# A change to a kernel

A Trainium2 kernel in raw Bass. Each change is traced through the code before it is run; then its result is given, and at the end why.

## The inputs

From the reference program:

~~~python
D_MODEL = 1024
BATCH = 1
SEQ = 256
DEPTH = 2
MEM_LEN = 256
GRID_W = 64
CHUNK = 128
Q_BLOCK = 128
EPS = 1e-6
GM_GROUPS = 4
GM_GROUP_DIM = 128
GM_WIDTH = GM_GROUPS * GM_GROUP_DIM
HEAD_DIM = 64
N_Q_HEADS = 8
N_KV_HEADS = 2
Q_PER_KV = N_Q_HEADS // N_KV_HEADS
ATT_WIDTH = N_Q_HEADS * HEAD_DIM
KV_WIDTH = N_KV_HEADS * HEAD_DIM
ROPE_THETA = 10000.0
MIX_WIDTH = GM_WIDTH + ATT_WIDTH
IN_WIDTH = 2 * GM_WIDTH + ATT_WIDTH + 2 * KV_WIDTH
SPLITS = (GM_WIDTH, 2 * GM_WIDTH, 2 * GM_WIDTH + ATT_WIDTH, 2 * GM_WIDTH + ATT_WIDTH + KV_WIDTH)
X_HEADS = 4
X_HEAD_DIM = D_MODEL // X_HEADS
N_EXPERTS = 16
EC_FACTOR = 2
EXPERT_FF = 1024
SB_HEADS = 4
DIL_HEADS = 4
HGRN_HEADS = 4
HGRN_DK = 128
HGRN_DV = 128
SB_WIDTH = SB_HEADS * HEAD_DIM
DIL_WIDTH = DIL_HEADS * HEAD_DIM
HGRN_WIDTH = HGRN_HEADS * HGRN_DV
HGRN_KDIM = HGRN_HEADS * HGRN_DK
MIX_WIDTH_2 = SB_WIDTH + DIL_WIDTH + HGRN_WIDTH
IN_WIDTH_2 = 3 * SB_WIDTH + 3 * DIL_WIDTH + 2 * HGRN_KDIM + 2 * HGRN_WIDTH
def setup_inputs(seed=0):
    out = dict(first_inputs(seed))
    for name, value in second_inputs(seed + 1).items():
        if name != "x":
            out[name + "_2"] = value
    return out
def setup_inputs(seed=0):
    import zlib
    import numpy as np
    out = dict(_drawn_inputs(seed))
    spreads = {}
    factors = {'xattn_norm_g': 5.376,
     'mem_norm_g': 3.352,
     'q_norm_g_2': 8.0,
     'k_norm_g_2': 8.0,
     'hgrn_norm_g_2': 6.237,
     'hgrn_lb_logits_2': 8.0}
    for name, (base, spread) in spreads.items():
        noise = np.random.default_rng([zlib.crc32(name.encode()), seed]).standard_normal(out[name].shape)
        drawn = base * np.exp(spread * noise) if base else spread * noise
        out[name] = jnp.asarray(drawn.astype(out[name].dtype))
    for name, factor in factors.items():
        out[name] = (out[name] * factor).astype(out[name].dtype)
    return out
~~~

## The kernel

This version passes the check below. Parts that the changes do not touch are left out, as marked.

~~~python
from contextlib import ExitStack
import numpy as np
import concourse.bass as bass
from concourse import mybir
F32 = mybir.dt.float32
U32 = mybir.dt.uint32
ALU = mybir.AluOpType
ACT = mybir.ActivationFunctionType
AX = mybir.AxisListType
P = 128
D = 1024
KT = D // P
S = 256
HALVES = S // P
LAYERS = 2
EPS = 1e-6
GM = 512
HD = 64
QH, KVH = 8, 2
XH, XD = 4, 256
NE, FF = 16, 1024
CAP = 2 * S // NE
GROUP = P // CAP
GROUPS = NE // GROUP
DFF = 2816
NMOD = 9
HH, HK = 4, 128
LB_FLOOR = 1e-30
NEG = -1e30
SLOTS = 4
CHUNK = 512
FFC = [min(CHUNK, DFF - c) for c in range(0, DFF, CHUNK)]
FKT = DFF // P
DOWN = [(k, min(KT, FKT - k)) for k in range(0, FKT, KT)]
LEVELS = 8
CONSTS = {}
def constant_table():
    parts, at = [], 0
    def put(name, a):
        nonlocal at
        a = np.asarray(a, np.float32).reshape(P, -1)
        CONSTS[name] = (at, a.shape[1])
        parts.append(a)
        at += a.shape[1]
# ... lines 45 to 47 left out
    put("iota", np.tile(np.arange(CAP), (P, NE)))
# ... lines 49 to 112 left out
    def done(self, l, name, g=0):
        part, i = self.step[name]
        return self.step0 + l * self.steps + i + 1 + (g * self.group_steps if part == 1 else 0)
    def slot(self, name):
        return self.position[name] % SLOTS
    def landings(self, l, name, g=0):
        p = self.position[name]
        k = sum(q % SLOTS == p % SLOTS for q in range(p))
        per_group = self.group_tiles // SLOTS if self.parts[1] else 0
        return 16 * (self.tile0[p % SLOTS] + l * self.slot_uses[p % SLOTS] + k + 1 + g * per_group)
    def slot_free(self, l, name, g=0):
        p = self.position[name]
        part = self.tiles[p][1]
        if part == 1 and p - SLOTS < self.n_head:
            return self.done(l, self.tiles[p - SLOTS + self.group_tiles][0], g - 1)
        if p >= SLOTS:
            return self.done(l, self.tiles[p - SLOTS][0], g)
        last = max(q for q in range(self.n_tiles) if q % SLOTS == p % SLOTS)
        if self.parts[1]:
            return self.done(l - 1, self.tiles[last - (GROUPS - 1) * self.group_tiles][0], GROUPS - 1)
        return self.done(l - 1, self.tiles[last][0])
    def pair(self, name):
        return self.result[name][1]
    def free(self, l, name, g=0):
        part, q, i = self.result[name]
        return 2 + 2 * (self.pair0[q] + l * self.uses[q] + i + (g * self.group_uses[q] if part == 1 else 0))
def mod_items(m):
    return [(f"m{m}_0", 1, 1), (f"m{m}_1", 0, 1)]
def head_one():
    def tiles(*names):
        return [(n, 1, 1) for n in names]
    def plain(*names):
        return [(n, 1, 0) for n in names]
    new = plain("T0a", "T0b") + tiles("in_q", "in_kv", "in_v", "in_u") + plain("ws", "qT", "kT", "S0", "S1", "mix")
# ... lines 147 to 153 left out
SPARE = 3
N_ROWS = 8
N_SMALL = 9
def group_one():
    items = [("gather", 1, 0)]
    for k in range(KT):
        items += [(f"g{k}", k == 0, 1), (f"u{k}", k == 0, 1)]
    items += [("midT", 1, 0)]
    items += [(f"d{k}", k == 0, 1) for k in range(KT)]
    items += [(f"spare{i}", i < 3, 0) for i in range(SPARE)]
    return items
def ffn_items(f, mods):
    mods, items = list(mods), []
    for c in range(len(FFC)):
        items += [(f"{f}g{c}", 1, 1), (f"{f}u{c}", 1, 1)]
        for m in [mods.pop(0)] if mods else []:
            items += mod_items(m) + [(f"mb{m}", 1, 0)]
    for n in range(D // CHUNK):
        items += [(f"{f}d{n}_{i}", i == 0, 1) for i in range(len(DOWN))]
    return items
def head_two():
    def tiles(*names):
        return [(n, 1, 1) for n in names]
    def plain(*names):
        return [(n, 1, 0) for n in names]
# ... lines 179 to 186 left out
def place(j):
    return 2 * (j % 2) + j // 2
STEP0 = 512
def two_blocks(nc: bass.Bass, w, out):
# ... lines 191 to 196 left out
    with ExitStack() as ctx:
        def sb(name, shape):
            return ctx.enter_context(nc.sbuf_tensor(name, shape, F32))
        def sem(name):
            return ctx.enter_context(nc.semaphore(name))
        n_const = sum(n for _, n in CONSTS.values())
        consts = sb("consts", [P, n_const])
        def const(name, *dims):
            a, n = CONSTS[name]
            ap = consts[:, a:a + n]
            if len(dims) == 2:
                ap = ap.rearrange("p (a b) -> p a b", a=dims[0])
            return ap
# ... lines 210 to 212 left out
        xn = sb("xn", [P, HALVES, D])
# ... lines 214 to 216 left out
        vectors = sb("vectors", [P, 96])
        g_mem, g_mix, g_xa, g_ffn, g_br, b_s, lbl, cT = (
            vectors[:, a:b] for a, b in ((0, 8), (8, 24), (24, 40), (40, 56), (56, 72), (72, 80), (80, 88), (88, 96)))
# ... lines 220 to 241 left out
        def cut(at, *dims):
            n = int(np.prod(dims))
            ap = work[:, at:at + n]
            if len(dims) == 2:
                return ap.rearrange("p (a b) -> p a b", a=dims[0])
            if len(dims) == 3:
                return ap.rearrange("p (a b c) -> p a b c", a=dims[0], b=dims[1])
            return ap
        memT = gate_b[:, 0:2, :].rearrange("p a b -> p (a b)").rearrange("p (k s) -> p k s", k=KT)
# ... lines 251 to 282 left out
        ps = [ctx.enter_context(nc.psum_tensor(f"ps{q}", [P, 2, CHUNK], F32)) for q in range(4)]
        load_i, load_c, load_x, load_m, load_r, load_p, stored = (
            sem(n) for n in ("load_i", "load_c", "load_x", "load_m", "load_r", "load_p", "stored"))
# ... lines 286 to 288 left out
        ss_ready, rstd_ready, xn_ready, x_ready = (sem(n) for n in ("ss_ready", "rstd_ready", "xn_ready", "x_ready"))
# ... lines 290 to 294 left out
        sm = {n: sem(n) for n in names}
        begin = ones_order
        def mcol_of(l, m, k, n=1):
            return mcol[:, bass.ds((l * NMOD + m) * KT + k, n)]
        block = ctx.enter_context(nc.Block())
        def read_out(eng, order, l, *names, g=0):
            for name in names:
                eng.wait_ge(pair_free[order.pair(name)], order.free(l, name, g) + 2)
        def finished(eng, order, l, name, g=0):
            eng.wait_ge(pe_step, order.done(l, name, g))
        @block.sync
        def _(sp):
            sp.dma_start(consts[:, 0:2 * P], w["consts"][:, 0:2 * P]).then_inc(load_i, 16)
            sp.dma_start(xn[:, :, :], w["mem"][0].rearrange("(h p) d -> p h d", p=P)).then_inc(load_m, 16)
            sp.dma_start(x[:, :, :], w["x"][0].rearrange("(h p) d -> p h d", p=P)).then_inc(load_x, 16)
            sp.wait_ge(load_r, 16 * N_ROWS)
            def tile(order, l, name, src, g=0):
                slot, cols = order.slot(name), src.shape[2]
                sp.wait_ge(pe_step, order.slot_free(l, name, g))
                sp.dma_start(ring[:, slot, 0:src.shape[1] * cols].rearrange("p (k n) -> p k n", n=cols),
                             src).then_inc(landed[slot], 16)
            def columns(name, l, c0, n, k0=0, nk=KT):
                return w[name][bass.ds(l, 1), k0 * P:(k0 + nk) * P, c0:c0 + n].rearrange("l (k p) n -> p (l k) n", p=P)
            def first_columns(name, l):
                rows_ = w[name].rearrange("l k n -> (l k) n")
                return rows_[bass.ds(l * D, D), 0:CHUNK].rearrange("(k p) n -> p k n", p=P)
            def mod_tiles(order, l, m):
                for i in range(2):
                    tile(order, l, f"m{m}_{i}", columns("w_mod_2", l, m * D + i * CHUNK, CHUNK))
# ... lines 324 to 340 left out
                    def experts(name, k):
                        return w[name][bass.ds(l, 1), bass.ds(g * GROUP, GROUP), k * P:(k + 1) * P, :].rearrange(
                            "l e p n -> p (l e) n")
# ... lines 344 to 348 left out
            def ffn_tiles(l, f, name, mods):
                mods = list(mods)
                for c, n in enumerate(FFC):
                    tile(two, l, f"{f}g{c}", columns(name + "_w_gate_2", l, c * CHUNK, n))
                    tile(two, l, f"{f}u{c}", columns(name + "_w_up_2", l, c * CHUNK, n))
                    if mods:
                        mod_tiles(two, l, mods.pop(0))
                for n in range(D // CHUNK):
                    for i, (k0, nk) in enumerate(DOWN):
                        tile(two, l, f"{f}d{n}_{i}", columns(name + "_w_down_2", l, n * CHUNK, CHUNK, k0, nk))
            with sp.Fori(0, LAYERS) as l:
# ... lines 360 to 364 left out
                ffn_tiles(l, "B", "ffn2", (8,))
            sp.wait_ge(x_ready, 8 + 3 * LAYERS)
            sp.dma_start(out[0].rearrange("(h p) d -> p h d", p=P), x[:, :, :]).then_inc(stored, 16)
            sp.wait_ge(stored, 16)
        @block.tensor
        def _(pe):
# ... lines 371 to 373 left out
            def result(order, l, name, g=0):
                pe.wait_ge(pair_free[order.pair(name)], order.free(l, name, g))
                return ps[order.pair(name)]
            def weights(order, l, name, cols=CHUNK, g=0, nk=KT):
                pe.wait_ge(landed[order.slot(name)], order.landings(l, name, g))
                return ring[:, order.slot(name), 0:nk * cols].rearrange("p (k n) -> p k n", n=cols)
            def step(ins, n=1):
                ins.then_inc(pe_step, n)
            def transposes(order, l, name, pieces, width=P, g=0):
                ps_ = result(order, l, name, g)
                for src, m, bank, col in pieces:
                    rows = src.shape[0]
                    last = pe.transpose(ps_[0:m, bank, col:col + rows], src, ident[0:rows, 0:rows])
                step(last)
            def rows_to_hT(order, l, ab, src=xn):
                for i in range(2):
                    transposes(order, l, ab[i], [
                        (src[:, h, (4 * i + 2 * b + kk) * P:(4 * i + 2 * b + kk + 1) * P], P, b, kk * S + h * P)
                        for b in range(2) for kk in range(2) for h in range(HALVES)])
            def by_token(order, l, name, aT, cols=CHUNK, first=True):
                w_, ps_ = weights(order, l, name, cols), result(order, l, name)
                for h in range(HALVES):
                    for k in range(KT):
                        last = pe.matmul(ps_[:, h, 0:cols], aT[:, k, h * P:(h + 1) * P], w_[:, k, :],
                                         start=(k == 0), stop=(k == KT - 1))
                step(last)
            def by_feature(order, l, name, aT, cols=CHUNK):
                w_, ps_ = weights(order, l, name, cols), result(order, l, name)
                for b in range(cols // P):
                    for k in range(KT):
                        last = pe.matmul(ps_[:, b // 2, (b % 2) * S:(b % 2 + 1) * S], w_[:, k, b * P:(b + 1) * P],
                                         aT[:, k, :], start=(k == 0), stop=(k == KT - 1))
                step(last)
            def mod(order, l, m):
                for i in range(2):
                    w_ = weights(order, l, f"m{m}_{i}")
                    ps_ = result(order, l, f"m{m}_0") if i == 0 else ps_
                    for r in range(2):
                        for j in range(4):
                            k = 4 * r + j
                            last = pe.matmul(ps_[32 * j:32 * j + 32, i, :], c32[:, k, :], w_[:, k, :],
                                             start=(r == 0), stop=(r == 1))
                    step(last)
# ... lines 417 to 443 left out
            with pe.Fori(0, LAYERS) as l:
                def norm_T(j, ab):
                    pe.wait_ge(xn_ready, 2 * (1 + 3 * l + j) + 2)
                    rows_to_hT(one, l, ab)
                    read_out(pe, one, l, *ab)
# ... lines 449 to 458 left out
                def att_scores(b):
                    h, hg = b // 2, b % 2
                    if b == 0:
                        read_out(pe, one, l, "qT", "kT")
                    ps_ = result(one, l, f"S{b}")
                    for j in range(4):
                        hd, at = 4 * hg + j, HD * (j % 2)
                        last = pe.matmul(ps_[:, j % 2, (j // 2) * S:(j // 2 + 1) * S],
                                         qkT[at:at + HD, hd // 2, h * P:(h + 1) * P],
                                         qkT[at:at + HD, 4 + hd // 4, :], start=True, stop=True)
                    step(last)
                def att_turn(b):
                    read_out(pe, one, l, f"S{b}")
                    transposes(one, l, f"P{b}", [(pr[:, b % 2, j * S + t * P:j * S + (t + 1) * P], P, j // 2, (j % 2) * S + t * P)
                                                 for j in range(4) for t in range(2)])
                def att_values(b):
                    hg = b % 2
                    read_out(pe, one, l, f"P{b}", *(["in_kv"] if b == 0 else []))
                    ps_ = result(one, l, f"V{b}")
                    for j in range(4):
                        for t in range(2):
                            last = pe.matmul(ps_[:, 0, j * HD:(j + 1) * HD],
                                             pTr[:, b % 2, j * S + t * P:j * S + (t + 1) * P],
                                             vv[:, t, hg * HD:(hg + 1) * HD], start=(t == 0), stop=(t == 1))
                    step(last)
# ... lines 484 to 505 left out
                att_values(3)
                by_token(one, l, "xv1", memT)
                pe.wait_ge(sm["merged"], l + 1)
                rows_to_hT(one, l, ("Ma", "Mb"))
# ... lines 510 to 573 left out
                with pe.Fori(0, GROUPS) as g:
                    ps_ = result(one, l, "gather", g)
                    for k in range(KT):
                        for h in range(HALVES):
                            last = pe.matmul(ps_[:, k // 4, (k % 4) * P:(k % 4 + 1) * P], xn[:, h, k * P:(k + 1) * P],
                                             sel[:, h, bass.ds(g * P, P)], start=(h == 0), stop=(h == 1))
                    step(last)
                    read_out(pe, one, l, "gather", g=g)
                    def experts(name, k, ps_, lhs, more=1):
                        w_ = weights(one, l, name, FF, g, GROUP)
                        for n in range(FF // CHUNK):
                            for e in range(GROUP):
                                last = pe.matmul(ps_[e * CAP:(e + 1) * CAP, n, :], lhs[:, k, e * CAP:(e + 1) * CAP],
                                                 w_[:, e, n * CHUNK:(n + 1) * CHUNK],
                                                 start=(k == 0), stop=(k == KT - 1))
                        step(last, more)
# ... lines 590 to 610 left out
            with pe.Fori(0, LAYERS) as l:
                def norm_T2(j, ab):
                    pe.wait_ge(xn_ready, 2 * (8 + 3 * l + j) + 2)
                    rows_to_hT(two, l, ab)
                    read_out(pe, two, l, *ab)
                def ffn(f, j, mods):
# ... lines 617 to 624 left out
                    for n in range(D // CHUNK):
                        for i, (k0, nk) in enumerate(DOWN):
# ... lines 627 to 635 left out
                            step(last)
                norm_T2(0, ("T0a", "T0b"))
                ffn("A", 0, (2, 5))
                norm_T2(1, ("T1a", "T1b"))
                decay = const("decay_sum", LEVELS + 1, P)
                def decays(i):
                    ps_ = result(two, l, f"HE{i}")
                    for j in range(HH):
                        for h in range(HALVES):
                            m = i if i < LEVELS - 1 else i + h
                            last = pe.matmul(ps_[:, j // 2, (j % 2) * S + h * P:(j % 2) * S + (h + 1) * P],
                                             lfn[:, h, j * HK:(j + 1) * HK], decay[:, m, :], start=True, stop=True)
                    step(last)
# ... lines 649 to 663 left out
                def dilated_out(h):
                    pe.wait_ge(sm["dp_ready"], 2 * l + h + 1)
                    transposes(two, l, f"DP{h}", [(dp[:, h, j * S + t * P:j * S + (t + 1) * P], P, j // 2, (j % 2) * S + t * P)
                                                  for j in range(4) for t in range(2)])
                    read_out(pe, two, l, f"DP{h}", *(["in_kdvd"] if h == 0 else []))
                    ps_ = result(two, l, f"DV{h}")
                    for i in range(4):
                        j = place(i)
                        for t in range(2):
                            last = pe.matmul(ps_[:, 0, i * HD:(i + 1) * HD], dpT[:, h, i * S + t * P:i * S + (t + 1) * P],
                                             va_vd[:, t, 256 + j * HD:256 + (j + 1) * HD], start=(t == 0), stop=(t == 1))
                    step(last)
# ... lines 676 to 775 left out
        def _(act):
# ... lines 777 to 787 left out
                (g_v, w["gm_v_norm_g"].partition_broadcast(P)),
                (w_s, w["gm_w_s"].rearrange("l g i j -> i (l g) j").rearrange("i (l g) j -> i l g j", l=LAYERS)),
                (router, w["w_router"].rearrange("l (k p) e -> p (l k) e", p=P)),
                (g_final, w["final_norm_g"].partition_broadcast(P)),
                (g_q2[:, :, :], w["q_norm_g_2"].partition_broadcast(P)),
                (g_k2[:, :, :], w["k_norm_g_2"].partition_broadcast(P)),
                (g_h[:, :, :], w["hgrn_norm_g_2"].partition_broadcast(P)),
            ]
            assert len(small_loads) == N_SMALL
            act.dma_start(consts[:, 2 * P:], w["consts"][:, 2 * P:]).then_inc(load_c, 16)
            for dst, src in small_loads:
                if len(dst.shape) == 3 and len(src.shape) == 4:
                    dst = dst.rearrange("p l (g j) -> p l g j", g=4)
                act.dma_start(dst, src, allow_slow_non_contiguous=True).then_inc(load_p, 16)
            def squares(r, src, scratch):
                for h in range(HALVES):
                    last = act.activation(scratch[:, h, :], src[:, h, :], ACT.Square, scale=D ** -0.5,
                                          accum_out=ss[:, h:h + 1])
                last.then_inc(ss_ready, 1)
            def copy(order, l, name, dst, src, func=ACT.Copy, after=None, n=2, g=0, **kw):
                finished(act, order, l, after or name, g)
                act.activation(dst, src(ps[order.pair(name)]), func, **kw).then_inc(pair_free[order.pair(name)], n)
            def flat(p):
                return p[:, :, :].rearrange("p a b -> p (a b)")
            def second_bank(order, l, name, dst, after=None, g=0):
                copy(order, l, name, dst, lambda p: p[:, 1, :], after=after, n=1, g=g)
            def hT_bank(order, l, ab, scale, bias=None, dst=hT):
                for i in range(2):
                    finished(act, order, l, ab[i])
                    p = ps[order.pair(ab[i])]
                    for kk in range(2):
                        k = 4 * i + 2 + kk
                        if bias is None:
                            last = act.activation(dst[:, k, :], p[:, 1, kk * S:(kk + 1) * S], ACT.Copy, scale=scale(k))
                        else:
                            last = act.activation(dst[:, k, :], p[:, 1, kk * S:(kk + 1) * S], ACT.Identity,
                                                  scale=scale(k), bias=bias(k))
                    last.then_inc(pair_free[order.pair(ab[i])], 1)
            def exps(order, l, name, b, dst):
                scale = {"S": HD ** -0.5, "X": XD ** -0.5}[name[0]]
                p = flat(ps[order.pair(name)])
                for j in range(4):
                    last = act.activation(dst[:, j * S:(j + 1) * S], p[:, j * S:(j + 1) * S], ACT.Exp,
                                          bias=nmax[:, b, j:j + 1], scale=scale, accum_out=ssum[:, b, j:j + 1])
                last.then_inc(pair_free[order.pair(name)], 2)
            act.wait_ge(load_m, 16)
            squares(0, xn, cut(0, HALVES, D))
            read_out(act, begin, 0, "G")
            hT_bank(begin, 0, ("T0a", "T0b"), lambda k: g_mem[:, k:k + 1], dst=memT)
            act.wait_ge(sm["c_silu"], 1)
            act.activation(c32[:, :, 0:1].rearrange("p k o -> p (k o)"), cT[:, :], ACT.Silu).then_inc(sm["c_ready"], 1)
            act.wait_ge(sm["lb_exp"], 1)
            act.activation(lbl[:, :], lbl[:, :], ACT.Exp).then_inc(sm["lb_sum"], 1)
            act.wait_ge(sm["lb_root"], 1)
            act.activation(lb_ln[:, :], lb_ln[:, :], ACT.Ln)
            act.activation(lb_ln1m[:, :], lb_1m[:, :], ACT.Ln).then_inc(sm["lb_log"], 1)
            def load_biases(l, order, last):
                finished(act, order, l - 1, last)
                act.dma_start(bm_now[:, :], w["b_mod_2"][bass.ds(l, 1), :].rearrange("l (u n) -> (l u) n", n=CHUNK)).then_inc(
                    sm["bm_ready"], 16)
            def mod(order, l, m, before):
                if before is not None:
                    finished(act, order, l, f"mb{before}")
                copy(order, l, f"m{m}_0", part[:, :, :], lambda p: p[:, :, :], after=f"m{m}_1")
            with act.Fori(0, LAYERS) as l:
                def norm(j, ab, gain, m=None, before=None):
                    act.wait_ge(x_ready, 1 + 3 * l + j)
                    squares(1 + 3 * l + j, x, xn)
                    if m is not None:
                        mod(one, l, m, before)
                    hT_bank(one, l, ab, lambda k: gain[:, bass.ds(l * KT + k, 1)])
                norm(0, ("T0a", "T0b"), g_mix)
                load_biases(l, one, "mb7")
                copy(one, l, "in_q", qk[:, :, 0:512], lambda p: p[:, :, :])
                finished(act, one, l, "in_kv")
                p = ps[one.pair("in_kv")]
                act.activation(qk[:, :, 512:640], p[:, :, 0:P], ACT.Copy)
                act.activation(vv[:, :, :], p[:, :, P:2 * P], ACT.Copy).then_inc(pair_free[one.pair("in_kv")], 2)
                copy(one, l, "in_v", vg[:, :, :], lambda p: p[:, :, :], ACT.Gelu_apprx_tanh)
                copy(one, l, "in_u", ug[:, :, :], lambda p: p[:, :, :], ACT.Gelu_apprx_tanh)
                copy(one, l, "ws", w_s_now, lambda p: p[:, 0, :])
                second_bank(one, l, "qT", qkT[:, 2:4, :].rearrange("p a b -> p (a b)"))
                copy(one, l, "kT", qkT[:, 4:6, :].rearrange("p a b -> p (a b)"), lambda p: p[:, 0, :])
                def keys(i):
                    copy(one, l, f"xk{i}", kxT[:, 4 * i:4 * i + 4, :].rearrange("p k s -> p (k s)"), flat)
                def values(i):
                    copy(one, l, f"xv{i}", vx[:, :, i * 512:(i + 1) * 512], lambda p: p[:, :, :])
                def att_exp(b):
                    act.wait_ge(sm["smax_ready"], 4 * l + b + 1)
                    exps(one, l, f"S{b}", b, pr[:, b % 2, :])
                def att_turn(b):
                    second_bank(one, l, f"P{b}", pTr[:, b % 2, 512:1024])
                att_exp(0)
                att_exp(1)
                keys(0)
                att_turn(0)
                att_exp(2)
                keys(1)
# ... lines 886 to 890 left out
                values(1)
                hT_bank(one, l, ("Ma", "Mb"), lambda k: g_br[:, bass.ds(l * KT + k, 1)])
                norm(1, ("T1a", "T1b"), g_xa, 0)
                for i in range(2):
# ... lines 895 to 899 left out
                for h in range(HALVES):
                    copy(one, l, f"XP{h}", pxT[:, 2:4, :, h * P:(h + 1) * P],
                         lambda p: p[:, 1, :].rearrange("p (j t q) -> p j t q", j=2, t=2), n=1)
                for i in range(2):
                    second_bank(one, l, ("XOa", "XOb")[i], oxT[:, 4 * i + 2:4 * i + 4, :].rearrange("p a b -> p (a b)"))
# ... lines 905 to 908 left out
                for h in range(HALVES):
                    last = act.activation(aff[:, h, :], p[:, 0, h * NE:(h + 1) * NE], ACT.Exp,
                                          bias=nmax[:, 0, h:h + 1], accum_out=ssum[:, 0, h:h + 1])
                last.then_inc(pair_free[one.pair("route")], 2)
# ... lines 913 to 915 left out
                with act.Fori(0, GROUPS) as g:
                    copy(one, l, "g0", act_mid[:, :], flat, ACT.Silu, after=f"g{KT - 1}", g=g)
                    second_bank(one, l, "midT", midT[:, 4:8, :].rearrange("p a b -> p (a b)"), g=g)
                    copy(one, l, "d0", ys[:, bass.ds(g, 1), :].rearrange("p a d -> p (a d)"), flat, after=f"d{KT - 1}", g=g)
            act.wait_ge(x_ready, 1 + 3 * LAYERS)
            squares(1 + 3 * LAYERS, x, xn)
            with act.Fori(0, LAYERS) as l:
                def norm2(j, ab):
                    act.wait_ge(x_ready, 8 + 3 * l + j)
                    squares(8 + 3 * l + j, x, xn)
                    hT_bank(two, l, ab, lambda k: mcol_of(l, 3 * j + 1, k), lambda k: mcol_of(l, 3 * j, k))
                def ffn(f, mods):
                    mods = list(mods)
                    for c, n in enumerate(FFC):
                        if c >= 2:
                            read_out(act, two, l, f"{f}u{c - 2}")
                        copy(two, l, f"{f}g{c}", sg[:, c % 2, 0:2 * n], lambda p: flat(p)[:, 0:2 * n], ACT.Silu)
                        if mods:
                            m = mods.pop(0)
                            mod(two, l, m, 2 if m == 5 else None)
                norm2(0, ("T0a", "T0b"))
                load_biases(l, two, "mb8")
                ffn("A", (2, 5))
                norm2(1, ("T1a", "T1b"))
                def decays(i):
                    if i >= 2:
                        act.wait_ge(sm["hq_ready"], LEVELS * l + i - 1)
                    copy(two, l, f"HE{i}", he[:, i % 2, :], flat, ACT.Exp)
                def two_parts(name, dst_a, dst_b):
                    finished(act, two, l, name)
                    p = ps[two.pair(name)]
                    act.activation(dst_a, p[:, :, 0:256], ACT.Copy)
                    act.activation(dst_b, p[:, :, 256:512], ACT.Copy).then_inc(pair_free[two.pair(name)], 2)
                copy(two, l, "in_fh", fz, flat)
                act.wait_ge(sm["fab_ready"], l + 1)
                act.activation(fa, fa, ACT.Exp, scale=-1.0)
                act.drain()
                act.activation(fa, fa, ACT.Ln, bias=1.0).then_inc(sm["flog"], 1)
                copy(two, l, "in_qka", qkaT[:, :, :].rearrange("p a b -> p (a b)"), flat)
                act.wait_ge(sm["fd_ready"], l + 1)
                act.activation(fd, fd, ACT.Exp, scale=-1.0)
                act.activation(khT[:, :, :].rearrange("p a b -> p (a b)"), fs, ACT.Exp, scale=-1.0)
                act.drain()
                act.activation(fd, fd, ACT.Ln, bias=1.0).then_inc(sm["fl2"], 1)
                act.wait_ge(sm["sp_in"], l + 1)
                act.activation(sp_both, sp_both, ACT.Exp, scale=-1.0)
                act.drain()
                act.activation(sp_both, sp_both, ACT.Ln, bias=1.0).then_inc(sm["st_log"], 1)
                copy(two, l, "in_qh", qhT[:, :, :].rearrange("p a b -> p (a b)"), flat, ACT.Silu)
                copy(two, l, "HL", lfn[:, :, :], lambda p: p[:, :, :])
                decays(0)
                decays(1)
                two_parts("in_vaqd", va_vd[:, :, 0:256], dq[:, :, 0:256])
                act.wait_ge(sm["w_arg"], l + 1)
                act.activation(z_both, z_both, ACT.Exp).then_inc(sm["w_exp"], 1)
                decays(2)
                decays(3)
                two_parts("in_kdvd", dq[:, :, 256:512], va_vd[:, :, 256:512])
                copy(two, l, "SV", xn[:, :, 0:256], lambda p: p[:, :, 0:256])
                decays(4)
                decays(5)
                copy(two, l, "in_ih", ih[:, :, :], lambda p: p[:, :, :])
                decays(6)
                decays(7)
                second_bank(two, l, "DT", dT[:, 2:4, :].rearrange("p a b -> p (a b)"))
                copy(two, l, "in_gh", gh[:, :, :], lambda p: p[:, :, :], ACT.Silu)
                for h in range(HALVES):
                    act.wait_ge(sm["dmax_ready"], 2 * l + h + 1)
                    for j in range(4):
                        last = act.activation(dp[:, h, j * S:(j + 1) * S], dp[:, h, j * S:(j + 1) * S], ACT.Exp,
                                              bias=nmax[:, h, j:j + 1], scale=HD ** -0.5)
                    last.then_inc(sm["dexp"], 1)
                copy(two, l, f"HS{LEVELS - 1}", at2[:, :, :].rearrange("p a b -> p (a b)"), lambda p: p[:, 0, :])
                for h in range(HALVES):
                    second_bank(two, l, f"DP{h}", dpT[:, h, 512:1024])
# ... lines 991 to 1000 left out
            def rms(r):
                pool.wait_ge(ss_ready, r + 1)
                pool.tensor_tensor(ms[:, :], ss[:, :], eps[:, :], ALU.add)
                pool.drain()
                pool.tensor_tensor(rstd[:, :], ms[:, :], mhalf[:, 0:2], ALU.pow).then_inc(rstd_ready, 1)
            def root(n, width):
                pool.wait_ge(var_ready, n + 1)
                pool.tensor_tensor(inv[:, 0:width], var[:, 0:width], mhalf[:, 0:width], ALU.pow).then_inc(inv_ready, 1)
# ... lines 1009 to 1030 left out
        def _(v):
            def flat(p):
                return p[:, :, :].rearrange("p a b -> p (a b)")
            def free(order, name, ins, n=2):
                ins.then_inc(pair_free[order.pair(name)], n)
            def norm_rows(r, src):
                v.wait_ge(rstd_ready, r + 1)
                for h in range(HALVES):
                    last = v.tensor_scalar(xn[:, h, :], src[:, h, :], rstd[:, h:h + 1], None, ALU.mult)
                last.then_inc(xn_ready, 2)
            def hT_bank(order, l, ab, scale, bias=None, dst=hT):
                for i in range(2):
                    finished(v, order, l, ab[i])
                    p = ps[order.pair(ab[i])]
                    for kk in range(2):
                        k = 4 * i + kk
                        if bias is None:
                            last = v.tensor_scalar(dst[:, k, :], p[:, 0, kk * S:(kk + 1) * S], scale(k), None, ALU.mult)
                        else:
                            last = v.tensor_scalar(dst[:, k, :], p[:, 0, kk * S:(kk + 1) * S], scale(k), bias(k), ALU.mult, ALU.add)
                    free(order, ab[i], last, 1)
            def first_bank(order, l, name, dst, g=0):
                finished(v, order, l, name, g)
                free(order, name, v.tensor_copy(dst, ps[order.pair(name)][:, 0, :]), 1)
            def add_to_x(order, l, names, between=None):
                for i, n in enumerate(names):
                    finished(v, order, l, n)
                    cols = slice(i * CHUNK, (i + 1) * CHUNK)
                    free(order, n, v.tensor_tensor(x[:, :, cols], x[:, :, cols], ps[order.pair(n)][:, :, :], ALU.add))
                    if i == 0 and between is not None:
                        shift_or_scale(l, between)
                v.drain().then_inc(x_ready, 1)
            def add_gated(order, l, names, last_steps, gate):
                for i, n in enumerate(names):
                    finished(v, order, l, last_steps[i])
                    cols = slice(i * CHUNK, (i + 1) * CHUNK)
                    g_ = gate_b[:, gate:gate + 1, cols].broadcast_to([P, HALVES, CHUNK])
                    free(order, n, v.tensor_tensor(tmp[:, :, :], ps[order.pair(n)][:, :, :], g_, ALU.mult))
                    v.drain()
                    v.tensor_tensor(x[:, :, cols], x[:, :, cols], tmp[:, :, :], ALU.add)
                    v.drain()
                v.drain().then_inc(x_ready, 1)
            def inverse_root(n, width, count):
                v.drain()
                v.tensor_scalar(var[:, 0:count], var[:, 0:count], 1.0 / width, EPS, ALU.mult, ALU.add).then_inc(var_ready, 1)
                v.wait_ge(inv_ready, n + 1)
            def sum_squares(src, scratch, out_):
                v.tensor_tensor(scratch, src, src, ALU.mult)
                v.drain()
                v.tensor_reduce(out_, scratch, AX.X, ALU.add)
            def rope(dst, src, cos, sin, a, b, ta, tb):
                heads = src.shape[1]
                c = cos.rearrange("p (o n) -> p o n", o=1).broadcast_to([P, heads, HD // 2])
                s_ = sin.rearrange("p (o n) -> p o n", o=1).broadcast_to([P, heads, HD // 2])
                v.tensor_tensor(ta, a(src), c, ALU.mult)
                v.tensor_tensor(tb, b(src), s_, ALU.mult)
                v.drain()
                v.tensor_tensor(a(dst), ta, tb, ALU.subtract)
                v.drain()
                v.tensor_tensor(ta, a(src), s_, ALU.mult)
                v.tensor_tensor(tb, b(src), c, ALU.mult)
                v.drain()
                v.tensor_tensor(b(dst), ta, tb, ALU.add)
                v.drain()
            def by_place(r):
                return r.rearrange("p (b a o) -> p b a o", b=2, o=1).broadcast_to([P, 2, 2, HD])
            def row_max(order, l, name, b, scale, ready):
                finished(v, order, l, name)
                v.tensor_reduce(smax[:, b, :], flat(ps[order.pair(name)]).rearrange("p (j s) -> p j s", j=4), AX.X, ALU.max)
                v.drain()
                v.tensor_scalar(nmax[:, b, :], smax[:, b, :], -scale, None, ALU.mult).then_inc(ready, 1)
            finished(v, begin, 0, "G")
            free(begin, "G", v.tensor_copy(vectors[:, :], ps[begin.pair("G")][:, 0, 0:96]))
            norm_rows(0, xn)
            hT_bank(begin, 0, ("T0a", "T0b"), lambda k: g_mem[:, k:k + 1], dst=memT)
            v.wait_ge(load_x, 16)
            v.drain().then_inc(x_ready, 1)
            a0, a1 = lbl[:, 0:HH], lbl[:, HH:2 * HH]
            v.tensor_tensor(lbt[:, 0, :], a0, a1, ALU.max)
            v.drain()
            v.tensor_tensor(a0, a0, lbt[:, 0, :], ALU.subtract)
            v.tensor_tensor(a1, a1, lbt[:, 0, :], ALU.subtract).then_inc(sm["lb_exp"], 1)
            v.wait_ge(sm["lb_sum"], 1)
            v.tensor_tensor(lbt[:, 0, :], a0, a1, ALU.add)
            v.drain()
            v.reciprocal(lbt[:, 1, :], lbt[:, 0, :])
            v.drain()
            v.tensor_tensor(a0, a0, lbt[:, 1, :], ALU.mult)
            v.tensor_tensor(a1, a1, lbt[:, 1, :], ALU.mult)
            v.drain()
            v.tensor_tensor(lbt[:, 2, :], a0, a1, ALU.add)
            v.drain()
            v.tensor_tensor(lb_ln[:, 0:HH], a0, a0, ALU.subtract)
            v.tensor_tensor(lb_ln[:, HH:2 * HH], lbt[:, 2, :], a0, ALU.subtract)
            v.drain()
            v.tensor_scalar(lb_ln[:, :], lb_ln[:, :], 0.0, 1.0 - EPS, ALU.max, ALU.min)
            v.drain()
            v.tensor_scalar(lb_1m[:, :], lb_ln[:, :], -1.0, 1.0, ALU.mult, ALU.add)
            v.tensor_scalar(lb_ln[:, :], lb_ln[:, :], LB_FLOOR, None, ALU.max).then_inc(sm["lb_floor"], 1)
            def shift_or_scale(l, m):
                finished(v, one, l, f"mb{m}")
                free(one, f"mb{m}", v.tensor_scalar(mcol_of(l, m, 0, KT), ps[one.pair(f"mb{m}")][:, 0, 0:KT],
                                                    1.0 if m % 3 else 0.0, None, ALU.add))
            with v.Fori(0, LAYERS) as l:
                def norm(j, ab, gain):
                    norm_rows(1 + 3 * l + j, x)
                    hT_bank(one, l, ab, lambda k: gain[:, bass.ds(l * KT + k, 1)])
                norm(0, ("T0a", "T0b"), g_mix)
                v.wait_ge(load_p, 16 * N_SMALL)
                v.wait_ge(load_c, 16)
                read_out(v, one, l, "in_q", "in_kv")
                heads = QH + KVH
                qk4 = qk[:, :, :].rearrange("p h (n d) -> p (h n) d", d=HD)
                sum_squares(qk4, sq1.rearrange("p (n d) -> p n d", d=HD), var[:, 0:2 * heads])
                inverse_root(3 * l, HD, 2 * heads)
                v.tensor_tensor(qk4, qk4, inv[:, 0:2 * heads].rearrange("p (n o) -> p n o", o=1).broadcast_to([P, 2 * heads, HD]), ALU.mult)
                v.drain()
                for h in range(HALVES):
                    q3, k3 = (qk[:, h, a:b].rearrange("p (n d) -> p n d", d=HD) for a, b in ((0, 512), (512, 640)))
                    v.tensor_tensor(q3, q3, g_q1[:, bass.ds(l, 1), :].broadcast_to([P, QH, HD]), ALU.mult)
                    v.tensor_tensor(k3, k3, g_k1[:, bass.ds(l, 1), :].broadcast_to([P, KVH, HD]), ALU.mult)
                v.drain()
                for h in range(HALVES):
                    rope(rq[:, h, :].rearrange("p (n d) -> p n d", d=HD), qk[:, h, :].rearrange("p (n d) -> p n d", d=HD),
                         const("cos1", 2, 32)[:, h, :], const("sin1", 2, 32)[:, h, :],
                         lambda t: t[:, :, 0:HD:2], lambda t: t[:, :, 1:HD:2],
                         t1[:, h, :].rearrange("p (n d) -> p n d", d=HD // 2), t2[:, h, :].rearrange("p (n d) -> p n d", d=HD // 2))
                for h in range(HALVES):
                    for j in range(KVH):
                        last = v.tensor_copy(kdup[:, h, j * P:(j + 1) * P].rearrange("p (n d) -> p n d", d=HD),
                                             rq[:, h, 512 + j * HD:512 + (j + 1) * HD].rearrange("p (o d) -> p o d", o=1).broadcast_to([P, 2, HD]))
                last.then_inc(sm["rope_ready"], 1)
                read_out(v, one, l, "in_v")
                sq_ = sq1[:, 0:1024].rearrange("p (h n) -> p h n", h=HALVES)
                sum_squares(vg[:, :, :], sq_, var[:, 0:2])
                inverse_root(3 * l + 1, GM, 2)
                for h in range(HALVES):
                    v.scalar_tensor_tensor(vg[:, h, :], vg[:, h, :], inv[:, h:h + 1],
                                           g_v[:, bass.ds(l, 1), :].rearrange("p a n -> p (a n)"), ALU.mult, ALU.mult)
                v.drain().then_inc(sm["v_ready"], 1)
                first_bank(one, l, "qT", qkT[:, 0:2, :].rearrange("p a b -> p (a b)"))
                def att_max(b):
                    row_max(one, l, f"S{b}", b, HD ** -0.5, sm["smax_ready"])
                def att_turn(b):
                    first_bank(one, l, f"P{b}", pTr[:, b % 2, 0:512])
                def att_out(b):
                    h, hg = b // 2, b % 2
                    read_out(v, one, l, f"S{b}")
                    v.reciprocal(rsum[:, b, :], ssum[:, b, :])
                    v.drain()
                    finished(v, one, l, f"V{b}")
                    free(one, f"V{b}", v.tensor_tensor(
                        xn[:, h, 512 + 256 * hg:768 + 256 * hg].rearrange("p (a b d) -> p b a d", b=2, d=HD),
                        ps[one.pair(f"V{b}")][:, 0, 0:256].rearrange("p (b a d) -> p b a d", b=2, d=HD),
                        by_place(rsum[:, b, :]), ALU.mult))
# ... lines 1186 to 1207 left out
                v.drain()
                sum_squares(xn[:, :, 512:1024], qk[:, :, 0:512], var[:, 2:4])
                inverse_root(3 * l + 2, GM, 4)
                for h in range(HALVES):
                    v.tensor_scalar(xn[:, h, 0:512], ug[:, h, :], inv[:, h:h + 1], None, ALU.mult)
                    v.tensor_scalar(xn[:, h, 512:1024], xn[:, h, 512:1024], inv[:, 2 + h:3 + h], None, ALU.mult)
                v.drain().then_inc(sm["merged"], 1)
                hT_bank(one, l, ("Ma", "Mb"), lambda k: g_br[:, bass.ds(l * KT + k, 1)])
                add_to_x(one, l, ("out0", "out1"))
                norm(1, ("T1a", "T1b"), g_xa)
# ... lines 1218 to 1251 left out
                for i in range(CAP // 8):
                    src, dst = aw[i % 2], aw[(i + 1) % 2]
                    v.max(small[0:NE, 8 * i:8 * i + 8], src)
                    v.drain()
                    v.match_replace(dst, small[0:NE, 8 * i:8 * i + 8], src, -1.0)
                    v.drain()
                taken, ones_, count = aw[2], aw[3], aw[4]
# ... lines 1259 to 1290 left out
                for h in range(HALVES):
                    finished(v, one, l, f"C{h}")
                    free(one, f"C{h}", v.tensor_tensor(x[:, h, :], x[:, h, :], flat(ps[one.pair(f"C{h}")]), ALU.add))
                v.drain().then_inc(x_ready, 1)
            v.wait_ge(sm["lb_log"], 1)
            v.tensor_scalar(lb_ln[:, :], lb_ln[:, :], 4.0, None, ALU.mult)
# ... lines 1297 to 1300 left out
            v.drain().then_inc(xn_ready, 2)
            v.drain().then_inc(x_ready, 1)
            with v.Fori(0, LAYERS) as l:
                def norm2(j, ab):
                    norm_rows(8 + 3 * l + j, x)
                    hT_bank(two, l, ab, lambda k: mcol_of(l, 3 * j + 1, k), lambda k: mcol_of(l, 3 * j, k))
                def mod(m):
                    finished(v, two, l, f"mb{m}")
                    free(two, f"mb{m}", v.tensor_scalar(gate_b[:, m // 3, :], flat(ps[two.pair(f"mb{m}")]),
                                                        1.0 if m == 5 else 0.5, None, ALU.mult))
                def ffn(f, mods, gate):
                    mods = list(mods)
                    for c, n in enumerate(FFC):
                        read_out(v, two, l, f"{f}g{c}")
                        finished(v, two, l, f"{f}u{c}")
                        free(two, f"{f}u{c}", v.tensor_tensor(
                            hmT[:, 4 * c:4 * c + n // P, :].rearrange("p a b -> p (a b)"),
                            sg[:, c % 2, 0:2 * n], flat(ps[two.pair(f"{f}u{c}")])[:, 0:2 * n], ALU.mult))
                        if mods:
                            mod(mods.pop(0))
                    v.drain()
                    add_gated(two, l, (f"{f}d0_0", f"{f}d1_0"), [f"{f}d{n}_{len(DOWN) - 1}" for n in range(2)], gate)
                norm2(0, ("T0a", "T0b"))
                ffn("A", (2, 5), 0)
                norm2(1, ("T1a", "T1b"))
# ... lines 1326 to 1344 left out
                def dilated_out(h):
                    first_bank(two, l, f"DP{h}", dpT[:, h, 0:512])
                    finished(v, two, l, f"DV{h}")
                    free(two, f"DV{h}", v.tensor_tensor(
                        xn[:, h, 256:512].rearrange("p (a b d) -> p b a d", b=2, d=HD),
                        ps[two.pair(f"DV{h}")][:, 0, 0:256].rearrange("p (b a d) -> p b a d", b=2, d=HD),
                        by_place(rsum[:, h, :]), ALU.mult))
                q_all, k_all = (t[:, :, :].rearrange("p a b -> p (a b)") for t in (qhT, khT))
                masks = const("level_mask", LEVELS, P).bitcast(U32)
                def products(i):
                    read_out(v, two, l, f"HE{i}", *(["in_qh"] if i == 0 else []))
                    b = 64 >> i if i < LEVELS - 1 else P
                    e_, o_, q_, k_ = (t.rearrange("p (n two b) -> p n two b", two=2, b=b)
                                      for t in (he[:, i % 2, :], hq[:, i % 2, :], q_all, k_all))
                    v.tensor_tensor(o_[:, :, 0, :], e_[:, :, 0, :], k_[:, :, 0, :], ALU.mult)
                    v.tensor_tensor(o_[:, :, 1, :], e_[:, :, 1, :], q_[:, :, 1, :], ALU.mult)
                    v.drain().then_inc(sm["hq_ready"], 1)
                def take(name, i):
                    finished(v, two, l, name)
                    free(two, name, v.copy_predicated(
                        at_[:, :, :], masks[:, i:i + 1, :].broadcast_to([P, 8, P]),
                        flat(ps[two.pair(name)]).rearrange("p (n t) -> p n t", n=8)))
                    v.drain()
# ... lines 1368 to 1414 left out
                for h in range(HALVES):
                    rope(dr[:, h, :].rearrange("p (n d) -> p n d", d=HD), dq[:, h, :].rearrange("p (n d) -> p n d", d=HD),
                         const("cos2", 2, 32)[:, h, :], const("sin2", 2, 32)[:, h, :],
                         lambda t: t[:, :, 0:HD // 2], lambda t: t[:, :, HD // 2:HD],
                         dt1[:, h, :].rearrange("p (n d) -> p n d", d=HD // 2), dt2[:, h, :].rearrange("p (n d) -> p n d", d=HD // 2))
                v.drain().then_inc(sm["drope_ready"], 1)
# ... lines 1421 to 1458 left out
                read_out(v, two, l, "in_gh")
                v.tensor_tensor(xn[:, :, 512:1024], ho[:, :, :], gh[:, :, :], ALU.mult).then_inc(sm["y_dve"], 1)
                for i in range(2):
                    first_bank(two, l, ("Ya", "Yb")[i], hT[:, 4 * i:4 * i + 2, :].rearrange("p a b -> p (a b)"))
# ... lines 1463 to 1465 left out
_INS = ["x", "mem", "mix_norm_g", "w_in", "gm_v_norm_g", "gm_w_s", "gm_b_s", "q_norm_g", "k_norm_g", "branch_norm_g",
# ... lines 1467 to 1470 left out
def kernel(**inputs):
# ... lines 1472 to 1475 left out
    for name in _INS + ["consts"]:
        a = constant_table() if name == "consts" else np.ascontiguousarray(inputs[name])
        arrays[f"in_{name}"] = a
        w[name] = nc.dram_tensor(f"in_{name}", a.shape, mybir.dt.from_np(a.dtype), kind="ExternalInput").ap()
    out = nc.dram_tensor("out_0", (1, S, D), F32, kind="ExternalOutput").ap()
# ... lines 1481 to 1484 left out
~~~

## The check

Each version is built for the chip and then run in the instruction-level simulator with its race detector on. The run must end, and the outputs must be finite and agree with the reference within bounds. A version can fail by a data race, a semaphore race, a deadlock, NaN or inf, wrong values, a read of memory that it has not written, or a refusal by the build. The simulator fills memory that was never written with NaN and refuses most reads of bytes that still belong to an earlier tile.

## Change 1, to the kernel above

~~~diff
--- before.py
+++ after.py
@@ -830,14 +830,13 @@
                     last = act.activation(dst[:, j * S:(j + 1) * S], p[:, j * S:(j + 1) * S], ACT.Exp,
                                           bias=nmax[:, b, j:j + 1], scale=scale, accum_out=ssum[:, b, j:j + 1])
                 last.then_inc(pair_free[order.pair(name)], 2)
+            act.wait_ge(sm["lb_exp"], 1)
+            act.activation(lbl[:, :], lbl[:, :], ACT.Exp).then_inc(sm["lb_sum"], 1)
             act.wait_ge(load_m, 16)
             squares(0, xn, cut(0, HALVES, D))
-            read_out(act, begin, 0, "G")
             hT_bank(begin, 0, ("T0a", "T0b"), lambda k: g_mem[:, k:k + 1], dst=memT)
             act.wait_ge(sm["c_silu"], 1)
             act.activation(c32[:, :, 0:1].rearrange("p k o -> p (k o)"), cT[:, :], ACT.Silu).then_inc(sm["c_ready"], 1)
-            act.wait_ge(sm["lb_exp"], 1)
-            act.activation(lbl[:, :], lbl[:, :], ACT.Exp).then_inc(sm["lb_sum"], 1)
             act.wait_ge(sm["lb_root"], 1)
             act.activation(lb_ln[:, :], lb_ln[:, :], ACT.Ln)
             act.activation(lb_ln1m[:, :], lb_1m[:, :], ACT.Ln).then_inc(sm["lb_log"], 1)
@@ -1101,10 +1100,6 @@
                 v.tensor_scalar(nmax[:, b, :], smax[:, b, :], -scale, None, ALU.mult).then_inc(ready, 1)
             finished(v, begin, 0, "G")
             free(begin, "G", v.tensor_copy(vectors[:, :], ps[begin.pair("G")][:, 0, 0:96]))
-            norm_rows(0, xn)
-            hT_bank(begin, 0, ("T0a", "T0b"), lambda k: g_mem[:, k:k + 1], dst=memT)
-            v.wait_ge(load_x, 16)
-            v.drain().then_inc(x_ready, 1)
             a0, a1 = lbl[:, 0:HH], lbl[:, HH:2 * HH]
             v.tensor_tensor(lbt[:, 0, :], a0, a1, ALU.max)
             v.drain()
@@ -1127,6 +1122,10 @@
             v.drain()
             v.tensor_scalar(lb_1m[:, :], lb_ln[:, :], -1.0, 1.0, ALU.mult, ALU.add)
             v.tensor_scalar(lb_ln[:, :], lb_ln[:, :], LB_FLOOR, None, ALU.max).then_inc(sm["lb_floor"], 1)
+            norm_rows(0, xn)
+            hT_bank(begin, 0, ("T0a", "T0b"), lambda k: g_mem[:, k:k + 1], dst=memT)
+            v.wait_ge(load_x, 16)
+            v.drain().then_inc(x_ready, 1)
             def shift_or_scale(l, m):
                 finished(v, one, l, f"mb{m}")
                 free(one, f"mb{m}", v.tensor_scalar(mcol_of(l, m, 0, KT), ps[one.pair(f"mb{m}")][:, 0, 0:KT],
~~~

### Trace

1. The diff, in order.
   - Act hunk, first part: the wait on `sm["lb_exp"]` and the Exp over `lbl` (incrementing `lb_sum`) now precede the `load_m` wait and `squares(0, ...)`.
   - Act hunk, removal: `read_out(act, begin, 0, "G")`, a wait on the `pair_free` of G's pair, is gone.
   - Act hunk, second part: the old place of the Exp, after the `c_ready` activation, is deleted.
   - Vector, first removal: `norm_rows(0, xn)`, `hT_bank(begin, ...)`, the `load_x` wait and `v.drain().then_inc(x_ready, 1)` leave the place between the copy into `vectors` and the `lbl` arithmetic.
   - Vector, addition: the same four lines return after the `lb_floor` increment.

2. Act's early wait: can it hang? `lb_exp` is raised by `v.tensor_tensor(a1, a1, lbt[:, 0, :], ALU.subtract).then_inc(sm["lb_exp"], 1)`. Before it, Vector now waits only on `finished(v, begin, 0, "G")`, a PE step. Act reaches `wait_ge(sm["lb_exp"], 1)`, gets 1, runs the Exp and sets `lb_sum` to 1. Vector's `wait_ge(sm["lb_sum"], 1)` then passes. Neither of these two waits needs `ss_ready`, `rstd_ready` or `xn_ready`. PE's G step lies in left-out lines, but it is the first of `begin`, and Vector waited for it first in the old order too. No cycle appears in the printed lines.

3. The rest of the prologue chain: Act `squares(0)` sets `ss_ready` to 1; Pool `rms(0)` waits for 1 and sets `rstd_ready` to 1; Vector `norm_rows(0, xn)` waits for 1 and sets `xn_ready` to 2. Vector reaches that point after `lb_floor`, having needed only PE's G step and `lb_sum`. Act needs `lb_root` only after its `hT_bank` and `c_silu`. Whether Pool takes `lb_floor` before or after `rms(0)`, both inputs arrive without needing `lb_root`. The lines for `lb_root` and `c_silu` are left out.

4. The removed `read_out`: what now orders Act's reads of `g_mem` (`vectors[:, 0:8]`) after Vector's write? Vector executes the copy, the max, `v.drain()`, then the two subtracts; the second raises `lb_exp`. That drain lies behind the copy, so the copy has landed before `lb_exp` becomes 1. Act waits for 1 before `hT_bank` and before reading `cT` (columns 88:96). The lost wait is covered by the moved one.

5. Now the new neighbours on Vector:
   `free(begin, "G", v.tensor_copy(vectors[:, :], ps[begin.pair("G")][:, 0, 0:96]))`
   `a0, a1 = lbl[:, 0:HH], lbl[:, HH:2 * HH]`
   `v.tensor_tensor(lbt[:, 0, :], a0, a1, ALU.max)`
   The copy writes columns 0 to 95. `lbl` is `vectors[:, 80:88]`, so `a0` is 80:84 and `a1` is 84:88, both inside the write. Does anything stand between the write and this read? The middle line only makes slices. `free` attaches an increment of 2 to `pair_free`, and Vector does not wait on it there.

6. What stood there before? `norm_rows` waited for `rstd_ready`, `hT_bank` waited for PE steps, and `v.drain().then_inc(x_ready, 1)` came last. That drain separated copy and max. It now follows `lb_floor`, so it no longer does so. The first drain after the copy comes after the max, too late for that read.

7. Could queue order on one engine suffice? The Trainium skill's VectorE page says that the pipeline flush between two Vector instructions does not make a same-engine read after write safe: without a semaphore or an intervening operation, the tail of the previous output was read stale on trn2. Here the read takes columns 80 to 87 of a 96-column write, precisely the tail, with zero operations between. The kernel's neighbouring dependent pairs (max then subtract, add then reciprocal) each have a `v.drain()`; this pair has none. The write and the read are unordered on every schedule.

8. Remaining places. The moved `norm_rows(0, xn)` overwrites `xn` after `rstd_ready`, which follows Act's squares of `xn`. The read of `lb_ln` for `lb_1m` and the in-place max after it stand next to each other as they did in the version that passes. `hT_bank` on Vector reads `g_mem` long after several drains. Act's Exp touches 80:88 while `hT_bank` reads 0:8, disjoint columns. `x_ready` still gets its first increment once, after `load_x`; only its moment is later.

9. Weighing. The semaphore counts are unchanged, no cycle shows, and operands and shapes are as they were. The one fault is the undrained read of `lbl` straight after the copy into `vectors`, met near the start of Vector's stream and independent of timing. With the race detector on, it should be reported as a data race before any value is compared.

Verdict before the run: it fails with a data race (chance of passing: 5 in 100).

### Result

The version failed with a data race.

~~~text
RaceCondition: Single-core race (core 0)
READ(vectors) without proper synchronization with prior op WRITE(vectors) which is DVE instruction #1, but this READ is only synchronized with DVE instructions through #0.
Prior Instruction I-5646 : DVE TensorCopy out=[dt.float32@vectors_set:[[96, 128], [1, 96]]] in=[dt.float32@ps0_set:[[1024, 128], [1, 96]]]  update:S[pair_free0]+=2
Current Instruction I-5647 : DVE TensorTensor out=[dt.float32@lbt_set:[[16, 128], [1, 4]]] in=[dt.float32@vectors_set+80:[[96, 128], [1, 4]], dt.float32@vectors_set+84:[[96, 128], [1, 4]]] op=AluOpType.max 
~~~

## Trying a fix

Step 5 found this fault and step 6 its origin. The message's DVE instruction #1 is the `tensor_copy` into `vectors`; the unsynchronized read is the `ALU.max` into `lbt` at `vectors+80` and `vectors+84`, which are `a0` and `a1`. A drain must stand between the two.

~~~diff
--- before.py
+++ after.py
@@ -1101,4 +1101,5 @@
             finished(v, begin, 0, "G")
             free(begin, "G", v.tensor_copy(vectors[:, :], ps[begin.pair("G")][:, 0, 0:96]))
+            v.drain()
             a0, a1 = lbl[:, 0:HH], lbl[:, HH:2 * HH]
             v.tensor_tensor(lbt[:, 0, :], a0, a1, ALU.max)
~~~

The drain completes the copy into `vectors` before the max reads columns 80 to 87, as the old drain before `x_ready` did. It raises no semaphore, so no count moves. The risk is a second fault hidden by the first: Act now reads `g_mem` and `cT` on the strength of `lb_exp` alone, which follows two drains behind the copy, and the left-out Pool and PE prologue might wait in another order. Both look sound in the printed lines. Chance of passing: 84 in 100.

The patched version passed the check.

The pass confirms that the undrained pair was the only fault the check met; the left-out prologue order held too, though the patched version was not run on a chip. The drain cures the fault and gives up no part of the change. The forecast's "`lb_exp` alone" is false. Before Act reads `g_mem` or `cT`, `finished(act, order, l, ab[i])` in `hT_bank` also stands.

## Why change 1 failed

The deciding rule is that the Vector engine's queue order does not make a read after write safe. It comes from the message and from the Trainium skill's VectorE page, whose measured stale reads leave a chip exposed too, though this exact pair was not run there. Before the change, the closing drain of the moved block, the one that raises `x_ready`, protected the pair.

The trace in hindsight. Steps 5 to 7 decided it, and they hold. Step 7's comparison with the neighbouring pairs was the quickest sign. Its "precisely the tail" is loose, since columns 88 to 95 follow the ones read, but nothing rests on it. The patched version settles the doubts of steps 2 to 4 and 8 on a hang, the lost `read_out` and the moved `norm_rows`, for it keeps these moves and passes. Step 3 rested on left-out lines for `lb_root` and `c_silu`, and step 2 for PE's G step.

To carry over. When a block that holds a drain or a wait moves from between instructions of one engine, check whether a write before the gap and a read after it touch the same columns with nothing left to order them. The two need not be direct neighbours, and views such as `lbl` inside `vectors` count.
